# A change to a kernel

A Trainium2 kernel in raw Bass. Each change is traced through the code before it is run; then its result is given, and at the end why.

## The inputs

From the reference program:

~~~python
D_MODEL = 1024
BATCH = 1
SEQ = 256
DEPTH = 2
CHUNK = 64
N_BRANCH = 3
POOL_GROUPS = 4
POOL_GW = 128
POOL_W = POOL_GROUPS * POOL_GW
POOL_WINDOWS = (2, 4, 8, 16)
ML_HEADS = 4
ML_DH = 128
ML_W = ML_HEADS * ML_DH
CONV_W = 4
FOX_HEADS = 8
FOX_DH = 64
FOX_W = FOX_HEADS * FOX_DH
Q_BLOCK = 128
D_FF = 2816
N_EXPERTS = 8
TOP_K = 2
D_FF_EXPERT = 3584
MOE_BLOCK = 128
NORM_EPS = 1e-6
IN_SIZES = (POOL_W, ML_W, ML_W, ML_W, ML_W, ML_HEADS, ML_HEADS, FOX_W, FOX_W, FOX_W, FOX_HEADS, N_BRANCH * D_MODEL)
IN_W = sum(IN_SIZES)
N_DENSE = (DEPTH + 1) // 2
N_MOE = DEPTH // 2
DEPTH_2 = 1
HEAD_DIM = 64
RWKV_HEADS = 6
RWKV_W = RWKV_HEADS * HEAD_DIM
D_DECAY_LORA = 64
D_AAA_LORA = 64
D_GATE_LORA = 128
RWKV_SPLITS = (RWKV_W, RWKV_W, RWKV_W, D_DECAY_LORA, D_AAA_LORA, D_GATE_LORA)
RWKV_COLS = sum(RWKV_SPLITS)
GN_EPS = 64e-5
NSA_Q_HEADS = 6
NSA_KV_GROUPS = 2
NSA_Q_PER_KV = NSA_Q_HEADS // NSA_KV_GROUPS
NSA_W = NSA_Q_HEADS * HEAD_DIM
NSA_N_BRANCH = 3
CMP_LEN = 32
def setup_inputs(seed=0):
    out = dict(first_inputs(seed))
    for name, value in second_inputs(seed + 1).items():
        if name != "x":
            out[name + "_2"] = value
    return out
def setup_inputs(seed=0):
    import zlib
    import numpy as np
    out = dict(_drawn_inputs(seed))
    spreads = {}
    factors = {'ml_b_i': 64.0,
     'post_mix_norm_2': 3.577,
     'pre_ffn_norm_2': 3.566,
     'post_ffn_norm_2': 18.462,
     'rw_k_k_2': 27.071,
     'rw_k_a_2': 4.239,
     'rw_gn_w_2': 4.492,
     'rw_gn_b_2': 5.612,
     'cmp_pe_k_2': 64.0,
     'cmp_pe_v_2': 8.0,
     's5_lam_re_2': 64.0,
     's5_lam_im_2': 26.096,
     's5_log_dt_2': 27.136,
     's5_b_re_2': 37.088,
     's5_b_im_2': 36.808,
     's5_c_re_2': 35.6,
     's5_c_im_2': 36.2,
     'conv_b_2': 3.63,
     'ple_norm_2': 35.787}
    for name, (base, spread) in spreads.items():
        noise = np.random.default_rng([zlib.crc32(name.encode()), seed]).standard_normal(out[name].shape)
        drawn = base * np.exp(spread * noise) if base else spread * noise
        out[name] = __import__('jax').numpy.asarray(drawn.astype(out[name].dtype))
    for name, factor in factors.items():
        out[name] = (out[name] * factor).astype(out[name].dtype)
    return out
~~~

## The kernel

This version passes the check below. Parts that the changes do not touch are left out, as marked.

~~~python
from contextlib import ExitStack
import numpy as np
import concourse.bass as bass
from concourse import mybir
F32 = mybir.dt.float32
I32 = mybir.dt.int32
ALU = mybir.AluOpType
ACT = mybir.ActivationFunctionType
AX = mybir.AxisListType
P = 128
T = 256
TT = T // P
D = 1024
KD = D // P
SLOTS = 7
# ... lines 16 to 32 left out
N_CMP, CMP_LEN, CMP_STRIDE = 15, 32, 16
# ... lines 34 to 36 left out
class Signal:
    def __init__(self, sem):
        self.sem, self.n = sem, 0
    def on(self, ins, by=1):
        ins.then_inc(self.sem, by)
        self.n += by
        return ins
# ... lines 44 to 46 left out
    def step(self, ins, signal=None):
        s = signal or self.own
        s.on(ins)
        self.e.wait_ge(s.sem, s.n)
    def wait(self, signal, n):
        self.e.wait_ge(signal.sem, n)
class Machine:
    def __init__(self, nc, a, ctx):
        self.nc, self.a, self.ctx = nc, a, ctx
        self.names = {}
        self.slots = SLOTS - 1
        sem = lambda name: ctx.enter_context(nc.semaphore(name))
        self.slab_in = [sem(f"slab_in{i}") for i in range(SLOTS)]
        self.slabs_used = sem("slabs_used")
        self.load_in = [sem(f"load_in{i}") for i in range(6)]
# ... lines 62 to 70 left out
        self.ring = self.sb("ring", [P, SLOTS, SLAB])
        self.bank = [ctx.enter_context(nc.psum_tensor(f"bank{i}", [P, 512], F32)) for i in range(8)]
    def sb(self, name, shape, dt=F32, ctx=None):
        self.made = self.names.get(name, 0)
        self.names[name] = self.made + 1
        name = f"{name}_{self.made}" if self.made else name
        return (ctx or self.ctx).enter_context(self.nc.sbuf_tensor(name, shape, dt))
    def signals(self, n):
        got = self.pools[self.turn][self.taken:self.taken + n]
        self.taken += n
        assert len(got) == n, "more semaphores than a pool has"
        return [Signal(s) for s in got]
    def sem(self):
        return self.signals(1)[0].sem
# ... lines 85 to 90 left out
    def add_slab(self, key, src, kt, n):
        self.number[key] = len(self.plan)
        self.plan.append((src, kt, n))
    def slab_view(self, i):
        _, kt, n = self.plan[i]
        return self.ring[:, i % self.slots, 0:kt * n].rearrange("p (k n) -> p k n", k=kt)
# ... lines 97 to 112 left out
    def mm(self, pe, out, lhsT, rhs, start, stop, signal=None, **kw):
        ins = pe.matmul(out, lhsT, rhs, start=start, stop=stop, **kw)
        if signal is not None:
            signal.on(ins)
# ... lines 117 to 121 left out
    def settle(self, pe, signal):
        pe.wait_ge(signal.sem, signal.n)
        if self.owed:
            pe.sem_inc(self.slabs_used, self.owed)
# ... lines 126 to 129 left out
def plan_slabs(m):
    a = m.a
    for l in range(2):
# ... lines 133 to 136 left out
        for h in range(2):
            for b in range(3):
                m.add_slab((l, "gate", b, h), rows(w, C_GATE + b * D + h * 512, 512), KD, 512)
        for h in range(2):
            for b, name in enumerate(("w_br_pool", "w_br_ml", "w_br_fox")):
# ... lines 142 to 144 left out
        if l == 0:
            for s in range(0, D_FF, 512):
# ... lines 147 to 149 left out
                m.add_slab(("ffd", s), a["ff_w_down"][0][s:s + n, :].rearrange("(k p) n -> p k n", p=P), n // P, D)
def plan_second(m):
# ... lines 152 to 158 left out
    for s in range(0, D_FF, 512):
# ... lines 160 to 162 left out
        m.add_slab(("2d", s), a["w_down_2"][0][s:s + n, :].rearrange("(k p) n -> p k n", p=P), n // P, D)
    m.add_slab(("2", "ple"), a["w_ple_2"][0].rearrange("(k p) n -> p k n", p=P), 2, D)
    for h in range(2):
        m.add_slab(("2", "pgate", h), rows(a["w_ple_gate_2"][0], h * 512, 512), KD, 512)
PARAM_ROWS = [
    [("mix_norm_g", 0, 8), ("pool_scale", 0, 4), ("ml_conv_w", 0, 32), ("ml_norm_g", 0, 4), ("ffn_norm_g", 0, 8),
     ("mix_norm_g", 1, 8), ("pool_scale", 1, 4), ("ml_conv_w", 1, 32), ("ml_norm_g", 1, 4), ("ffn_norm_g", 1, 8),
# ... lines 170 to 183 left out
def param_source(a, name, at, n):
    if name in ("conv_w_2", "conv_b_2"):
        v = flat(a[name])
        return v[at * P:(at + n) * P].rearrange("(r p) -> r p", p=P)
    v = flat(a[name]) if at is None else flat(a[name][at])
    return v.rearrange("(r p) -> r p", p=P)
def setup(m):
    nc, a = m.nc, m.a
    m.xT = m.sb("xT", [P, KD, T])
    m.hT = m.sb("hT", [P, KD, T])
    m.ident = m.sb("ident", [P, P])
    m.ones = m.sb("ones", [P, P])
    m.pair_ones = m.sb("pair_ones", [P, P])
    m.dist = m.sb("dist", [P, 384])
    m.cmask = m.sb("cmask", [P, 384])
    m.kmask = m.sb("kmask", [P, 384])
    m.onehot = m.sb("onehot", [8, 8, P])
    m.invcnt = m.sb("invcnt", [P, 16])
    m.eps = m.sb("eps", [P, 2])
    m.rowmod = m.sb("rowmod", [P, 16])
# ... lines 204 to 216 stand in the diff
            for name, at, n in table:
                m.at[(name, at or 0)] = (t, r)
                r += n
            n_tab.append(r)
# ... lines 221 to 255 stand in the diff
                k.step(g.memset(m.eps[:, 0:1], EPS))
                k.step(g.memset(m.eps[:, 1:2], GN_EPS))
                k.step(g.memset(m.rowmod[:], 1.0))
                k.step(g.memset(m.onehot[:], 0.0))
                k.step(g.iota(iota_i[:], pattern=[[1, 16]], base=1, channel_multiplier=0))
                k.step(g.iota(m.dist[:, 0:128], pattern=[[-1, 128]], base=0, channel_multiplier=1,
# ... lines 262 to 269 stand in the diff
                                base=-64, pattern=[[1, P]], channel_multiplier=0))
                for x in (m.dist, m.cmask):
                    for c in (0, 256):
                        k.step(g.affine_select(out=x[:, c:c + P], in_=x[:, c:c + P], compare_op=ALU.is_ge, fill=BIG,
                                        base=0, pattern=[[-1, P]], channel_multiplier=1))
                for c in (0, 256):
                    k.step(g.affine_select(out=m.kmask[:, c:c + P], in_=m.kmask[:, c:c + P], compare_op=ALU.is_ge, fill=-BIG,
                                    base=0, pattern=[[1, P]], channel_multiplier=-1))
                k.step(g.affine_select(out=m.onehot[:], in_=m.onehot[:], compare_op=ALU.not_equal, fill=1.0, base=0,
                                pattern=[[-1, 8], [0, P]], channel_multiplier=1))
                k.step(g.affine_select(out=m.rowmod[:, 0:8], in_=m.rowmod[:, 0:8], compare_op=ALU.is_ge, fill=0.0, base=0,
                                       pattern=[[-16, 8]], channel_multiplier=1))
                k.step(g.affine_select(out=m.rowmod[:, 0:8], in_=m.rowmod[:, 0:8], compare_op=ALU.is_ge, fill=0.0, base=15,
                                       pattern=[[16, 8]], channel_multiplier=-1), consts)
# ... lines 284 to 318 stand in the diff
        rstd = m.sb("norm_rstd", [P, T], ctx=ctx)
        sq_ready, sum_ready, root_ready, vchain = m.signals(4)
        with nc.Block() as block:
            @block.scalar
            def _(act):
                act.activation(sq[:], src, ACT.Square).then_inc(sq_ready.sem, 1)
                act.wait_ge(sum_ready.sem, 1)
                act.activation(rstd[:], m.bank[7][:, 0:T], ACT.Sqrt, scale=1.0 / width, bias=m.eps[:, 0:1]).then_inc(root_ready.sem, 1)
            @block.tensor
            def _(pe):
                pe.wait_ge(sq_ready.sem, 1)
                for k in range(tiles):
                    m.mm(pe, m.bank[7][:, 0:T], m.ones[:], sq[:, k, :], k == 0, k == tiles - 1,
                         sum_ready if k == tiles - 1 else None)
            @block.vector
            def _(v):
                k_ = Engine(v, vchain.sem)
                v.wait_ge(root_ready.sem, 1)
                k_.step(v.reciprocal(rstd[:], rstd[:]))
                for k in range(tiles):
                    to = dst[:, k, :] if add_to is None else sq[:, k, :]
                    ins = v.scalar_tensor_tensor(out=to, in0=src[:, k, :], scalar=par(m, name, l, k), in1=rstd[:],
                                                 op0=ALU.mult, op1=ALU.mult)
# ... lines 342 to 347 stand in the diff
        m.end_block()
def projections(m, jobs, evacuate, vector_extra=None, extra=None):
    nc = m.nc
    pair_ready, pair_out = m.signals(2)
    pairs = []
    for j, (key, rhs, kt, outs) in enumerate(jobs):
        for q in range(0, len(outs), 2):
            pairs.append((j, q, key, rhs, kt, outs[q:q + 2], q + 2 >= len(outs)))
    with nc.Block() as block:
        @block.tensor
        def _(pe):
            for i, (j, q, key, rhs, kt, outs, last) in enumerate(pairs):
# ... lines 360 to 362 left out
                for h, (c, n) in enumerate(outs):
# ... lines 364 to 371 left out
        def _(v):
            for i, (j, q, key, rhs, kt, outs, last) in enumerate(pairs):
                v.wait_ge(pair_ready.sem, i + 1)
                for h, (c, n) in enumerate(outs):
                    ins = evacuate(v, j, q + h, m.bank[i % 4][0:n, h * T:(h + 1) * T])
                pair_out.on(ins)
        @block.sync
        def _(sp):
            m.prefetch(sp)
        if extra:
            extra(block)
    m.end_block()
def token_major(m, jobs):
    nc = m.nc
    ready, out = m.signals(2)
    with nc.Block() as block:
        @block.tensor
        def _(pe):
            i = 0
            for key, dst, c0, n in jobs:
                w = m.slab(pe, key)
                for t in range(TT):
                    if i >= 4:
                        pe.wait_ge(out.sem, i - 3)
                    for k in range(KD):
                        m.mm(pe, m.bank[i % 4][:, 0:n], m.hT[:, k, t * P:(t + 1) * P], w[:, k, c0:c0 + n], k == 0,
# ... lines 398 to 402 left out
        def _(v):
            i = 0
            for key, dst, c0, n in jobs:
                for t in range(TT):
                    v.wait_ge(ready.sem, i + 1)
                    out.on(v.tensor_copy(dst[:, t, :], m.bank[i % 4][:, 0:n]))
                    i += 1
        @block.sync
        def _(sp):
            m.prefetch(sp)
# ... lines 413 to 415 left out
class GateLogits:
# ... lines 417 to 419 left out
    def start(self, places, per_move=1):
        self.places, self.per_move = places, per_move
        self.made0, self.moved0 = self.made, self.moved
        self.ready, self.out = self.m.signals(2)
    def make(self, pe):
# ... lines 425 to 427 left out
        bank, c = self.places[i % len(self.places)]
        before = i // self.per_move * self.per_move + self.per_move - len(self.places)
        if before > 0 and i % self.per_move == 0:
            pe.wait_ge(self.out.sem, before)
        for k in range(KD):
            m.mm(pe, m.bank[bank][:, c:c + T], w[:, k, t * P:(t + 1) * P], m.hT[:, k, :], k == 0, k == KD - 1,
# ... lines 434 to 437 left out
    def move(self, act):
        n, i = self.per_move, self.moved - self.moved0
        act.wait_ge(self.ready.sem, i + n)
        bank, c = self.places[i % len(self.places)]
        part, at = divmod(self.moved, 8)
        act.activation(self.logits[part][:, at:at + n, :],
                       self.m.bank[bank][:, c:c + n * T].rearrange("p (c n) -> p c n", c=n), ACT.Copy).then_inc(self.out.sem, n)
        self.moved += n
def mixing(m, l):
    nc, a = m.nc, m.a
    rmsnorm(m, m.xT[:], m.hT, "mix_norm_g", l)
    with ExitStack() as ctx:
        sb = lambda name, shape: m.sb(f"{name}_{l}", shape, ctx=ctx)
# ... lines 451 to 459 left out
        with ExitStack() as c2:
            raw = m.sb(f"qk_raw_{l}", [P, 8, CONV_W - 1 + T], ctx=c2)
            wsm = m.sb(f"w_small_{l}", [P, KD, 16], ctx=c2)
            wgrp = m.sb(f"w_grp_{l}", [P, 4, P], ctx=c2)
            dT = m.sb(f"pool_d_{l}", [P, 4, T], ctx=c2)
            cs = m.sb(f"pool_cs_{l}", [P, 4, T], ctx=c2)
            def small_loads(block):
                @block.scalar
                def _(act):
                    w = a["w_in"][l]
                    act.dma_start(wsm[:, :, 0:8], rows(w, C_MLI, 8)).then_inc(m.load_in[2], 16)
# ... lines 471 to 476 stand in the diff
                if j < 3:
                    return v.tensor_copy(raw[:, (j - 1) * 4 + n, CONV_W - 1:], ps)
            projections(m, [((l, "pool"), m.hT, KD, tiles_of(4)), ((l, "mlq"), m.hT, KD, tiles_of(4)),
                            ((l, "mlk"), m.hT, KD, tiles_of(4))], put, extra=small_loads)
            token_major(m, [((l, "mlv"), mv, 0, 512)])
            def put(v, j, n, ps):
                if j == 1:
                    return v.tensor_scalar(fq[:, n, :], ps, FOX_DH ** -0.5, None, ALU.mult)
                if j < 3:
                    return v.tensor_copy((mo, fq, fk)[j][:, n, :], ps)
                to, b = ((gi, m.small[0:4, l:l + 1]), (gf, m.small[0:4, 2 + l:3 + l]), (ff, m.small[0:8, 4 + l:5 + l]))[j - 3]
                return v.tensor_scalar(to[:], ps, b, None, ALU.add)
            projections(m, [((l, "mlo"), m.hT, KD, tiles_of(4)), ((l, "fxq"), m.hT, KD, tiles_of(4)),
                            ((l, "fxk"), m.hT, KD, tiles_of(4)), (wsm, m.hT, KD, [(0, 4)]), (wsm, m.hT, KD, [(4, 4)]),
                            (wsm, m.hT, KD, [(8, 8)])], put)
# ... lines 492 to 504 left out
        projections(m, [((l, "out", h), merged, KD, tiles_of(4)) for h in range(2)],
                    lambda v, j, n, ps: v.tensor_tensor(m.xT[:, 4 * j + n, :], m.xT[:, 4 * j + n, :], ps, ALU.add))
def local_mixers(m, l, u, cs, dT, wgrp, y_pool, raw, acc, qk, mo, gi, gf, ff, gates):
    nc = m.nc
    with ExitStack() as ctx:
# ... lines 510 to 512 left out
        vchain, achain, d_ready, pool_ready, conv_ready, exp_ready, ln_ready, one_in, plus_ready = m.signals(9)
        gates.start([(6, 0), (7, 0)])
        with nc.Block() as block:
            @block.gpsimd
            def _(g):
                g.memset(one[:], 1.0).then_inc(one_in.sem, 1)
            @block.vector
            def _(v):
                k = Engine(v, vchain.sem)
                v.memset(raw[:, :, 0:CONV_W - 1], 0.0)
                for g, w in enumerate(POOL_WINDOWS):
                    k.step(v.tensor_tensor_scan(cs[:, g, :], u[:, g, :], u[:, g, :], 0.0, ALU.add, ALU.bypass))
                for g, w in enumerate(POOL_WINDOWS):
                    k.step(v.tensor_tensor(dT[:, g, w:], cs[:, g, w:], cs[:, g, 0:T - w], ALU.subtract))
                for g, w in enumerate(POOL_WINDOWS):
# ... lines 528 to 530 left out
                for g, w in enumerate(POOL_WINDOWS):
                    ins = v.tensor_tensor(dT[:, g, 0:w], dT[:, g, 0:w], u[:, g, 0:w], ALU.subtract)
                k.step(ins, d_ready)
                for tap in range(CONV_W):
                    for t in range(8):
                        w = par(m, "ml_conv_w", l, tap * 8 + t)
                        src = raw[:, t, tap:tap + T]
                        if tap == 0:
                            ins = v.tensor_scalar(acc[:, t, :], src, w, None, ALU.mult)
                        else:
                            ins = v.scalar_tensor_tensor(out=acc[:, t, :], in0=src, scalar=w, in1=acc[:, t, :],
# ... lines 542 to 550 left out
                plus_ready.on(ins)
# ... lines 552 to 580 left out
            def _(pe):
                for _ in range(2):
                    gates.make(pe)
                pe.wait_ge(d_ready.sem, 1)
                for g in range(4):
                    m.mm(pe, m.bank[g // 2][:, (g % 2) * T:(g % 2 + 1) * T], wgrp[:, g, :], dT[:, g, :], True, True,
                         pool_ready if g == 3 else None)
                for _ in range(6):
                    gates.make(pe)
            @block.sync
            def _(sp):
                m.prefetch(sp)
        m.end_block()
def mlstm(m, l, ctx, qk, mv, mo, gi, gf, y_ml, gates):
    nc = m.nc
    sb = lambda name, shape: m.sb(f"{name}_{l}", shape, ctx=ctx)
# ... lines 597 to 605 left out
    vchain, achain, stats, gt_ready, gt_out, bc_ready, e_ready, w_ready, qk_ready, p_ready, nd_ready, h_ready, sq_ready, \
        ms_ready, rs_ready, floor_ready, den_ready, head_out = m.signals(18)
# ... lines 608 to 691 left out
        def _(sp):
            m.prefetch(sp)
    m.end_block()
def attention(m, name, ctx, heads, put, gates=None, extra=None):
# ... lines 696 to 705 left out
    with nc.Block() as block:
        @block.tensor
        def _(pe):
# ... lines 709 to 722 left out
            for i in range(n):
# ... lines 724 to 733 left out
                pe.transpose(m.bank[2 + b][:, T:384], X[:, b, T:384], m.ident[:]).then_inc(pt_ready.sem, 1)
# ... lines 735 to 770 left out
        if extra:
            extra(block)
# ... lines 773 to 788 left out
        def _(sp):
            m.prefetch(sp)
    m.end_block()
def merge(m, l, ctx, ys, gates, merged):
    nc = m.nc
    tmp = m.sb(f"gated_{l}", [P, 2, T], ctx=ctx)
    br_ready, sig_ready, br_out, vchain = m.signals(4)
    order = [(hf, b, t) for hf in range(2) for b in range(3) for t in range(4)]
    with nc.Block() as block:
        @block.tensor
        def _(pe):
            for i, (hf, b, t) in enumerate(order):
# ... lines 801 to 810 left out
        def _(act):
            for g in range(len(order) // 4):
                part = gates[g // 2][:, g % 2 * 4:g % 2 * 4 + 4, :]
                act.activation(part, part, ACT.Sigmoid).then_inc(sig_ready.sem, 1)
        @block.vector
        def _(v):
            k = Engine(v, vchain.sem)
            for i, (hf, b, t) in enumerate(order):
# ... lines 819 to 825 left out
                else:
                    k.step(v.tensor_tensor(tmp[:, i % 2, :], gates[i // 8][:, i % 8, :], ps, ALU.mult), br_out)
                    k.step(v.tensor_tensor(to, to, tmp[:, i % 2, :], ALU.add))
        @block.sync
        def _(sp):
            m.prefetch(sp)
    m.end_block()
def gated_ffn(m, name, pname, l, keys, act_tile, act_tile_v, tail, extra_bufs):
    nc = m.nc
    nf = D_FF // P
    pair_ready, sig_ready, act_ready, down_done, y_ready, vchain, achain = m.signals(7)
    with ExitStack() as ctx:
# ... lines 838 to 840 left out
        sg = dict(conv=m.signals(1)[0], pair=pair_ready, sig=sig_ready, act=act_ready, down=down_done)
        with nc.Block() as block:
            @block.tensor
            def _(pe):
# ... lines 845 to 854 left out
                for f in range(nf):
                    if f >= 4:
                        pe.wait_ge(act_ready.sem, f - 3)
                    for h in range(2):
                        w = slab(h, f)
                        for k in range(KD):
                            m.mm(pe, m.bank[f % 4][:, h * T:(h + 1) * T], w[:, k, (f % 4) * P:(f % 4 + 1) * P],
                                 m.hT[:, k, :], k == 0, k == KD - 1, pair_ready if h and k == KD - 1 else None)
# ... lines 863 to 869 left out
            def _(act_e):
                k = Engine(act_e, achain.sem)
                for f in range(nf):
                    act_tile(act_e, k, f, m.bank[f % 4], gate[:, f % 2, :], bufs, sg)
# ... lines 874 to 876 left out
                for f in range(nf):
                    if f >= 4:
                        v.wait_ge(down_done.sem, f - 3)
                    act_tile_v(v, k, f, m.bank[f % 4], gate[:, f % 2, :], act[:, f % 4, :], bufs, sg)
                v.wait_ge(down_done.sem, nf)
                for q in range(4):
                    tail(v, q, m.bank[4 + q][:].rearrange("p (c n) -> p c n", c=2))
            @block.sync
            def _(sp):
# ... lines 886 to 892 stand in the diff
            act.wait_ge(sg["act"].sem, f - 1)
        act.activation(gate, bank[:, 0:T], ACT.Silu).then_inc(sg["sig"].sem, 1)
    def times_up(v, k, f, bank, gate, act, bufs, sg):
        v.wait_ge(sg["sig"].sem, f + 1)
        v.tensor_tensor(act, gate, bank[:, T:2 * T], ALU.mult).then_inc(sg["act"].sem, 1)
    def tail(v, q, ps):
        v.tensor_tensor(m.xT[:, 2 * q:2 * q + 2, :], m.xT[:, 2 * q:2 * q + 2, :], ps, ALU.add)
    gated_ffn(m, "ffn", None, 0, ("ffg", "ffu", "ffd"), silu, times_up, tail, [])
def conv_ffn(m):
    rmsnorm(m, m.xT[:], m.hT, "pre_ffn_norm_2")
# ... lines 903 to 913 left out
        for h, to in ((0, bufs[0][:, f % 2, :]), (1, bufs[1][:, 0, :])):
# ... lines 915 to 923 left out
    def tail(v, q, ps):
        v.tensor_copy(m.hT[:, 2 * q:2 * q + 2, :], ps)
    gated_ffn(m, "cffn", None, 0, ("2g", "2u", "2d"), gelu, conv, tail, [("cgate", [P, 2, T]), ("cup", [P, 1, T])])
    rmsnorm(m, m.hT[:], None, "post_ffn_norm_2", add_to=m.xT)
# ... lines 928 to 933 left out
def plan_experts(m):
    a = m.a
    for e in range(N_EXPERTS):
        for w, (b0, nb) in enumerate(WAVES):
            for key, name in (("eg", "moe_w_gate"), ("eu", "moe_w_up")):
                for q in range(KD // 2):
                    src = a[name][0, e, q * 2 * P:(q + 1) * 2 * P, b0 * P:(b0 + nb) * P]
                    m.add_slab((key, e, w, q), src.rearrange("(k p) n -> p k n", p=P), 2, nb * P)
        for w, (b0, nb) in enumerate(WAVES):
            for q in range(nb // 4):
                f = (b0 + 4 * q) * P
                m.add_slab(("ed", e, w, q), a["moe_w_down"][0, e, f:f + 4 * P, :].rearrange("(k p) n -> p k n", p=P), 4, D)
class Experts:
    def __init__(self, m, ctx):
        self.m = m
        sb = lambda name, shape, dt=F32: m.sb(f"moe_{name}", shape, dt, ctx=ctx)
        spare = m.ring[:, SLOTS - 1, :]
        self.h_tok = spare[:, 0:TT * D].rearrange("p (t n) -> p t n", t=TT)
        self.wd, self.yx = spare[:, 2 * D:3 * D], spare[:, 3 * D:4 * D]
# ... lines 953 to 966 left out
        self.actT = [sb(f"actT{w}", [P, GRP, nb, 32]) for w, (b0, nb) in enumerate(WAVES)]
# ... lines 968 to 973 left out
def moe(m):
    rmsnorm(m, m.xT[:], m.hT, "ffn_norm_g", 1)
# ... lines 976 to 980 left out
def route(m, x):
    nc, a = m.nc, m.a
    with ExitStack() as ctx:
        sb = lambda name, shape, dt=F32: m.sb(f"route_{name}", shape, dt, ctx=ctx)
# ... lines 985 to 989 left out
        vchain, gchain, consts, lg_ready, mask_ready, pos_ready, e_ready, top_ready, hturn = m.signals(9)
        with nc.Block() as block:
            @block.sync
            def _(sp):
                sp.dma_start(wr[:], a["moe_w_router"][0].rearrange("(k p) e -> p k e", p=P)).then_inc(m.load_in[3], 16)
                m.prefetch(sp)
            @block.gpsimd
            def _(g_):
                k = Engine(g_, gchain.sem)
                k.step(g_.memset(tri[:], 1.0))
                k.step(g_.affine_select(out=tri[:], in_=tri[:], compare_op=ALU.is_gt, fill=0.0, base=0,
                                        pattern=[[1, P]], channel_multiplier=-1))
                k.step(g_.iota(x.iota[:], pattern=[[1, P]], base=0, channel_multiplier=0,
                               allow_small_or_imprecise_dtypes=True), consts)
                k.step(g_.iota(x.slot[:], pattern=[[32, GRP]], base=0, channel_multiplier=1,
# ... lines 1005 to 1007 left out
                k.step(g_.iota(x.slotx[:, 0:2 * N_EXPERTS], pattern=[[0, N_EXPERTS], [P, 2]], base=CAP, channel_multiplier=1,
                               allow_small_or_imprecise_dtypes=True))
                k.step(g_.memset(x.slotx[:, N_CO - 1:N_CO], -5.0))
                for i, (pattern, base) in enumerate((([[1, 2 * N_EXPERTS]], 1), ([[1, 2 * N_EXPERTS]], 0),
                                                     ([[1, N_EXPERTS], [0, 2]], 0))):
                    k.step(g_.iota(x.ids[:, i, :], pattern=pattern, base=base, channel_multiplier=0,
# ... lines 1014 to 1016 left out
                k.step(g_.iota(x.stepf[:, 2 * N_STEPS + 1:3 * N_STEPS], pattern=[[0, N_EXTRA], [1, D_FFE // P]], base=0,
                               channel_multiplier=0, allow_small_or_imprecise_dtypes=True))
            @block.tensor
            def _(pe):
                pe.wait_ge(m.load_in[3], 16)
                for t in range(TT):
                    for k in range(KD):
                        ins = pe.matmul(m.bank[0][:, 8 * t:8 * t + 8], m.hT[:, k, t * P:(t + 1) * P], wr[:, k, :],
                                        start=(k == 0), stop=(k == KD - 1))
                ins.then_inc(lg_ready.sem, 1)
                for j in range(TT * KD):
                    t, k = divmod(j, KD)
                    pe.transpose(m.bank[1 + j // 4][:, (j % 4) * P:(j % 4 + 1) * P], m.hT[:, k, t * P:(t + 1) * P],
                                 m.ident[:]).then_inc(hturn.sem, 1)
                pe.wait_ge(mask_ready.sem, 1)
                pe.wait_ge(consts.sem, 1)
# ... lines 1033 to 1049 left out
            def _(v):
# ... lines 1051 to 1069 left out
                v.wait_ge(consts.sem, 1)
# ... lines 1071 to 1289 left out
        def _(sp):
            m.prefetch(sp)
    m.end_block()
def extra_jobs(m, x):
# ... lines 1294 to 1304 left out
    with nc.Block() as block:
        @block.sync
        def _(sp):
            m.prefetch(sp)
            src = [a[f"moe_w_{n}"][0].rearrange("e (k p) (f n) -> p e f k n", p=P, n=P) for n in ("gate", "up")]
            down = a["moe_w_down"][0].rearrange("e (f p) n -> p e f n", p=P)
            sp.sem_inc(added.sem, 1)
# ... lines 1312 to 1375 left out
def chunk_masks(m, ctx):
# ... lines 1377 to 1380 left out
    with ExitStack() as c2:
# ... lines 1382 to 1384 left out
        with nc.Block() as block:
            @block.gpsimd
            def _(g):
# ... lines 1388 to 1393 left out
                for i in range(7):
                    w = 2 ** i
                    v = blocks[:, i, :].rearrange("p (j w) -> p j w", w=w)
                    k.step(g.affine_select(out=v, in_=v, compare_op=ALU.is_ge, fill=0.0, base=0,
                                           pattern=[[-w, P // w], [0, w]], channel_multiplier=1))
                    k.step(g.affine_select(out=v, in_=v, compare_op=ALU.is_ge, fill=0.0, base=w - 1,
                                           pattern=[[w, P // w], [0, w]], channel_multiplier=-1))
                k.step(g.affine_select(out=up[:], in_=up[:], compare_op=ALU.is_gt, fill=0.0, base=0, pattern=[[1, P]],
                                       channel_multiplier=-1))
                k.step(g.affine_select(out=incl[:], in_=incl[:], compare_op=ALU.is_ge, fill=0.0, base=0, pattern=[[1, P]],
                                       channel_multiplier=-1), g_done)
# ... lines 1405 to 1415 left out
            def _(sp):
                m.prefetch(sp)
        m.end_block()
    return levels, strict, incl, reset
def rwkv(m, mixT):
    nc, a_ = m.nc, m.a
    with ExitStack() as ctx:
        sb = lambda name, shape: m.sb(f"rw_{name}", shape, ctx=ctx)
# ... lines 1424 to 1427 left out
        with ExitStack() as c2:
            raw = m.sb("rw_raw", [P, 11, 1 + T], ctx=c2)
            base = [0, 3, 6, 9]
# ... lines 1431 to 1449 left out
def rwkv_prepare(m, ctx, raw, rw, sw, av, g, t3, dc, reset):
# ... lines 1451 to 1458 left out
    with nc.Block() as block:
        @block.sync
        def _(sp):
            sp.dma_start(w2[0:64, :], a_["rw_w2_2"][0]).then_inc(m.load_in[4], 16)
            sp.dma_start(w2[64:128, :], a_["rw_a2_2"][0]).then_inc(m.load_in[4], 16)
            sp.dma_start(g2[:], a_["rw_g2_2"][0]).then_inc(m.load_in[4], 16)
            m.prefetch(sp)
        @block.vector
        def _(v):
# ... lines 1468 to 1495 left out
            for p in range(3):
                src = half(7, p) if p < 2 else half(6, 1)
# ... lines 1498 to 1528 left out
        def _(pe):
            pe.wait_ge(m.load_in[4], 48)
# ... lines 1531 to 1549 left out
def rwkv_turn(m, vch, beta, kappa, alpha, vt, bt, kt, LT, strict):
    nc = m.nc
    lt_ready, turned, out = m.signals(3)
    sets = [(src, dst, t) for src, dst in ((vch, vt), (beta, bt), (kappa, kt)) for t in range(TT)]
    with nc.Block() as block:
        @block.tensor
        def _(pe):
            head_products(m, pe, beta, alpha, 0, lt_ready)
            for i, (src, dst, t) in enumerate(sets):
                b = (4 + i) % 8
                if b < 4:
                    pe.wait_ge(out.sem, 4)
                for p in range(3):
                    ins = pe.transpose(m.bank[b][:, p * P:(p + 1) * P], src[:, p, t * P:(t + 1) * P], m.ident[:])
                ins.then_inc(turned.sem, 1)
        @block.vector
        def _(v):
            for q in range(4):
                v.wait_ge(lt_ready.sem, q + 1)
                out.on(masked_out(m, v, 0, LT, q, strict))
            for i, (src, dst, t) in enumerate(sets):
                v.wait_ge(turned.sem, i + 1)
                v.tensor_copy(dst[:, t, :], m.bank[(4 + i) % 8][:, 0:RW_W])
        @block.sync
        def _(sp):
            m.prefetch(sp)
# ... lines 1576 to 1591 left out
def rwkv_invert(m, LT, LM, PP, X, XT, levels):
    nc = m.nc
    x_in, lm_ready, p_ready, p_out, dx_ready, x_out = m.signals(6)
    b4 = lambda b: m.bank[b][:].rearrange("p (a n) -> p a n", a=4)
    with nc.Block() as block:
        @block.vector
        def _(v):
            idt = m.ident[:].rearrange("p (a n) -> p a n", a=1).broadcast_to([P, 12, P])
            v.tensor_copy(X[:], idt)
            v.tensor_copy(XT[:], idt).then_inc(x_in.sem, 1)
# ... lines 1602 to 1614 left out
        def _(pe):
            pe.wait_ge(x_in.sem, 1)
# ... lines 1617 to 1635 left out
        def _(sp):
            m.prefetch(sp)
    m.end_block()
def rwkv_products(m, alpha, beta, kappa, rho, KT, QB, QK, strict, incl):
# ... lines 1640 to 1642 left out
    with nc.Block() as block:
        @block.tensor
        def _(pe):
            for i, (keys, queries, dst, mask) in enumerate(jobs):
                if i == 2:
                    pe.wait_ge(out.sem, 4)
                head_products(m, pe, keys, queries, 4 * (i % 2), ready)
        @block.vector
        def _(v):
            for i, (keys, queries, dst, mask) in enumerate(jobs):
                for q in range(4):
                    v.wait_ge(ready.sem, 4 * i + q + 1)
                    masked_out(m, v, 4 * (i % 2), dst, q, mask).then_inc(out.sem, 1)
        @block.sync
        def _(sp):
            m.prefetch(sp)
# ... lines 1659 to 1726 left out
        def _(sp):
            m.prefetch(sp)
# ... lines 1729 to 1735 left out
        def _(pe):
            for p in range(3):
                ins = pe.matmul(m.bank[p // 2][:, (p % 2) * T:(p % 2 + 1) * T], m.pair_ones[:], O[:, p, :], start=True, stop=True)
            ins.then_inc(mean_ready.sem, 1)
            pe.wait_ge(sq_ready.sem, 1)
            for p in range(3):
                ins = pe.matmul(m.bank[2 + p // 2][:, (p % 2) * T:(p % 2 + 1) * T], m.pair_ones[:], sq[:, p, :], start=True,
                                stop=True)
            ins.then_inc(var_ready.sem, 1)
        @block.scalar
        def _(act):
            act.wait_ge(d_ready.sem, 1)
            act.activation(sq[:], O[:], ACT.Square).then_inc(sq_ready.sem, 1)
            act.wait_ge(var_ready.sem, 1)
            for p in range(3):
                ins = act.activation(sq[:, p, :], m.bank[2 + p // 2][:, (p % 2) * T:(p % 2 + 1) * T], ACT.Sqrt,
                                     scale=1.0 / HD, bias=m.eps[:, 1:2])
            ins.then_inc(root.sem, 1)
# ... lines 1754 to 1770 left out
        def _(sp):
            m.prefetch(sp)
# ... lines 1773 to 1791 left out
        sb = lambda name, shape: m.sb(name, shape, ctx=ctx)
# ... lines 1793 to 1828 left out
        def _(v):
            v.tensor_tensor(mixT[:, 3:6, :], mixT[:, 3:6, :], ob[:], ALU.add)
        @block.sync
        def _(sp):
            m.prefetch(sp)
# ... lines 1834 to 1875 left out
        def _(sp):
            m.prefetch(sp)
    m.end_block()
def nsa_constants(m, ctx, kv, gl, swap, gsel, gb):
    nc = m.nc
    gchain, c_done, sig, ready, out = m.signals(5)
    with nc.Block() as block:
        @block.gpsimd
        def _(g):
# ... lines 1885 to 1887 left out
            for base in (64, -64):
                k.step(g.affine_select(out=swap[:], in_=swap[:], compare_op=ALU.not_equal, fill=1.0, base=base,
                                       pattern=[[-1, P]], channel_multiplier=1))
            v = gsel[:].rearrange("r (p b) (h n) -> r p b h n", p=3, h=2)
            for p in range(3):
                k.step(g.affine_select(out=v[:, p], in_=v[:, p], compare_op=ALU.not_equal, fill=1.0, base=-6 * p,
                                       pattern=[[-1, 3], [-3, 2], [0, 64]], channel_multiplier=1),
                       c_done if p == 2 else None)
        @block.scalar
        def _(act):
            act.activation(gl[:], gl[:], ACT.Sigmoid).then_inc(sig.sem, 1)
        @block.tensor
        def _(pe):
            pe.wait_ge(c_done.sem, 1)
            for j in range(4):
                pe.matmul(m.bank[j // 2][:, (j % 2) * T:(j % 2 + 1) * T], swap[:], kv[:, j, :], start=True, stop=True)\
                    .then_inc(ready.sem, 1)
            pe.wait_ge(sig.sem, 1)
            for j in range(9):
                pe.matmul(m.bank[2 + j // 2][:, (j % 2) * T:(j % 2 + 1) * T], gsel[:, j, :], gl[:], start=True, stop=True)\
                    .then_inc(ready.sem, 1)
        @block.vector
        def _(v):
            v.wait_ge(ready.sem, 13)
            for b in range(2):
                v.tensor_copy(kv[:, 4 + 2 * b:6 + 2 * b, :], m.bank[b][:].rearrange("p (a n) -> p a n", a=2))
            for b in range(4):
                v.tensor_copy(gb[:, 2 * b:2 * b + 2, :], m.bank[2 + b][:].rearrange("p (a n) -> p a n", a=2))
            v.tensor_copy(gb[:, 8, :], m.bank[6][:, 0:T])
        @block.sync
        def _(sp):
            m.prefetch(sp)
    m.end_block()
def nsa_compressed(m, ctx, q, kv, gb, mixT):
    nc, a = m.nc, m.a
    nm = CMP_LEN // 2
    sb = lambda name, shape: m.sb(f"cmp_{name}", shape, ctx=ctx)
# ... lines 1925 to 1937 left out
    with nc.Block() as block:
        @block.sync
        def _(sp):
            for i, x in enumerate("kv"):
                sp.dma_start(w1[i][:], a[f"cmp_w1_{x}_2"][0].rearrange("(m p) h -> p m h", p=P)).then_inc(w_in.sem, 16)
                sp.dma_start(w2[i][:], a[f"cmp_w2_{x}_2"][0]).then_inc(w_in.sem, 16)
            m.prefetch(sp)
        @block.gpsimd
        def _(g):
            k = Engine(g, gchain.sem)
            k.step(g.iota(dist[:], pattern=[[P, TT], [-CMP_STRIDE, N_CMP]], base=-(CMP_LEN - 1), channel_multiplier=1,
                          allow_small_or_imprecise_dtypes=True), d_ready)
            k.step(g.memset(mask[:], 1.0))
            k.step(g.affine_select(out=dist[:], in_=dist[:], compare_op=ALU.is_ge, fill=BIG, base=-(CMP_LEN - 1),
                                   pattern=[[P, TT], [-CMP_STRIDE, N_CMP]], channel_multiplier=1))
            k.step(g.affine_select(out=mask[:], in_=mask[:], compare_op=ALU.is_ge, fill=0.0, base=-(CMP_LEN - 1),
                                   pattern=[[P, TT], [-CMP_STRIDE, N_CMP]], channel_multiplier=1), c_done)
        @block.vector
        def _(v):
            k = Engine(v, vchain.sem)
            for x in range(2):
                name = ("cmp_pe_k_2", "cmp_pe_v_2")[x]
                for g in range(2):
                    for e in range(2):
                        rows_ = slice(64 * e, 64 * e + 64)
                        src = kv[rows_, x + (0 if g == e else 4), :].rearrange("p (n c e) -> p n c e", c=8, e=2)
# ... lines 1964 to 1999 left out
        def _(act):
            act.wait_ge(h_ready.sem, 1)
            act.activation(hid[:, :, 0:N_CMP], m.bank[0][:, 0:64].rearrange("p (a n) -> p a n", a=4)[:, :, 0:N_CMP],
                           ACT.Gelu_apprx_tanh).then_inc(hid_ready.sem, 1)
            act.wait_ge(s_in.sem, 1)
            act.activation(S[:, :, 0:N_CMP], S[:, :, 0:N_CMP], ACT.Exp).then_inc(x_ready.sem, 1)
# ... lines 2006 to 2046 left out
class S5:
    def __init__(self, m, ctx, us, mixT):
        self.m, self.us, self.mixT = m, us, mixT
        sb = lambda name, shape: m.sb(f"s5_{name}", shape, ctx=ctx)
# ... lines 2051 to 2056 left out
        self.table = m.ring[:, SLOTS - 1, :].rearrange("p (a t n) -> p a t n", a=2, t=NT)
    def prepare(self):
# ... lines 2059 to 2063 left out
        with ExitStack() as ctx:
# ... lines 2065 to 2072 left out
            with nc.Block() as block:
                @block.sync
                def _(sp):
                    sp.dma_start(ldt[:], a["s5_log_dt_2"][0:1, :].broadcast_to([P, S5_G])).then_inc(dt_in.sem, 16)
# ... lines 2077 to 2085 left out
                def _(g):
                    k = Engine(g, gchain.sem)
                    k.step(g.memset(gm[:], 1.0))
                    k.step(g.memset(gm[0:64, 1:2], 0.0))
                    k.step(g.memset(gm[64:128, 0:1], 0.0))
                    k.step(g.iota(tcol[:], pattern=[[1, T]], base=0, channel_multiplier=0,
                                  allow_small_or_imprecise_dtypes=True), c_done)
# ... lines 2093 to 2179 left out
    def scan(self):
        m, us, mixT, NT, BT, CT, wglu = self.m, self.us, self.mixT, self.NT, self.BT, self.CT, self.wglu
        nc = m.nc
        with ExitStack() as ctx:
# ... lines 2184 to 2189 left out
            with nc.Block() as block:
# ... lines 2191 to 2250 left out
                def _(g):
                    for t in range(NT):
# ... lines 2253 to 2256 left out
                        g.tensor_tensor(post[:, b, 2, :], z[:, b, 0, :], self.table[:, 0, t, :], ALU.mult).then_inc(gchain.sem, 1)
                        g.wait_ge(gchain.sem, t + 1)
                        g.tensor_tensor(post[:, b, 3, :], z[:, b, 1, :], self.table[:, 1, t, :], ALU.mult).then_inc(g_ready.sem, 1)
                @block.scalar
                def _(act):
                    for t in range(NT):
                        act.activation(self.table[:, :, t, :], self.table[:, :, t, :], ACT.Sin, scale=2.0 * PI_INSIDE).then_inc(trig.sem, 1)
                    act.wait_ge(y_in.sem, 1)
                    act.activation(us[:], gl[:], ACT.Gelu_apprx_tanh).then_inc(gelu.sem, 1)
                    act.wait_ge(glu_ready.sem, 1)
                    act.activation(gl[:], m.bank[3][:].rearrange("p (a n) -> p a n", a=2), ACT.Sigmoid).then_inc(sg_ready.sem, 1)
                @block.sync
                def _(sp):
                    m.prefetch(sp)
# ... lines 2271 to 2275 left out
        k.step(v.scalar_tensor_tensor(out=x, in0=t, scalar=-part, in1=x, op0=ALU.mult, op1=ALU.add))
    k.step(v.tensor_scalar(x, x, PI_INSIDE, -PI_INSIDE, ALU.min, ALU.max), signal)
def ple(m):
    nc, a = m.nc, m.a
    with ExitStack() as ctx:
# ... lines 2281 to 2284 left out
        p_in, turned = m.signals(2)
        with nc.Block() as block:
            @block.sync
            def _(sp):
                sp.dma_start(pin[:], a["p_2"][0, 0].rearrange("(t p) d -> p t d", p=P)).then_inc(p_in.sem, 16)
                m.prefetch(sp)
            @block.tensor
            def _(pe):
                pe.wait_ge(p_in.sem, 16)
                for k in range(PLE // P):
                    for t in range(TT):
                        ins = pe.transpose(m.bank[0][:, k * T + t * P:k * T + (t + 1) * P], pin[:, t, k * P:(k + 1) * P], m.ident[:])
                ins.then_inc(turned.sem, 1)
            @block.vector
            def _(v):
                v.wait_ge(turned.sem, 1)
                v.tensor_copy(pT[:], m.bank[0][:].rearrange("p (k n) -> p k n", k=2))
# ... lines 2302 to 2309 left out
            def _(act):
                act.activation(g[:], g[:], ACT.Sigmoid).then_inc(sig_ready.sem, 1)
            @block.vector
            def _(v):
                k = Engine(v, vchain.sem)
                v.wait_ge(sig_ready.sem, 1)
                k.step(v.tensor_tensor(e[:], e[:], g[:], ALU.mult))
                v.tensor_tensor(m.xT[:], m.xT[:], e[:], ALU.add)
            @block.sync
            def _(sp):
                m.clear_last(sp)
# ... lines 2321 to 2342 left out
def finish(m):
    nc, a = m.nc, m.a
    with ExitStack() as ctx:
        y = m.sb("y_out", [P, TT, D], ctx=ctx)
        turned, copied, stored = m.signals(3)
        with nc.Block() as block:
            @block.tensor
            def _(pe):
                for j in range(TT * KD):
                    t, k = divmod(j, KD)
                    pe.transpose(m.bank[j // 4][:, (j % 4) * P:(j % 4 + 1) * P], m.xT[:, k, t * P:(t + 1) * P],
                                 m.ident[:]).then_inc(turned.sem, 1)
            @block.vector
            def _(v):
                for q in range(4):
                    v.wait_ge(turned.sem, 4 * q + 4)
                    v.tensor_copy(y[:, q // 2, (q % 2) * 512:(q % 2 + 1) * 512], m.bank[q][:]).then_inc(copied.sem, 1)
            @block.sync
            def _(sp):
                out = a["out"][0].rearrange("(t p) d -> p t d", p=P)
                for t in range(TT):
                    sp.wait_ge(copied.sem, 2 * t + 2)
                    sp.dma_start(out[:, t, :], y[:, t, :]).then_inc(stored.sem, 16)
                sp.wait_ge(stored.sem, 16 * TT)
# ... lines 2367 to 2379 left out
~~~

## The check

Each version is built for the chip and then run in the instruction-level simulator with its race detector on. The run must end, and the outputs must be finite and agree with the reference within bounds. A version can fail by a data race, a semaphore race, a deadlock, NaN or inf, wrong values, a read of memory that it has not written, or a refusal by the build. The simulator fills memory that was never written with NaN and refuses most reads of bytes that still belong to an earlier tile. The race detector takes semaphore waits and drains, with what follows from them, as order. Queue order serves between TensorE's matmuls and transposes, except in the row-tile case below; on another engine it does not order a compute instruction's write after an earlier compute instruction's read, whatever the distance. It also counts as data races, when nothing orders them, two engines on one PSUM bank and 32-partition quadrant, reads included; two matmuls from different row tiles of one tiling mode into one bank and quadrant; and two Pool instructions in which different Q7 cores both read or both write the same 16 partitions, the cores being counted from each operand's start partition. A wait on an engine's compute instruction covers its earlier compute instructions. Most reads of SBUF or PSUM bytes last written under another tensor's name are refused, padding included.

## Change 1, to the kernel above

~~~diff
--- before.py
+++ after.py
@@ -204,13 +204,12 @@
     m.param = m.sb("param", [P, 4, P])
     m.small = m.sb("small", [8, 8])
     m.rbias = m.sb("rbias", [P, 8])
-    m.zeros = m.sb("zeros", [P, P])
+    m.ptab = ptab = m.ring[:, SLOTS - 1, 0:4 * P].rearrange("p (t n) -> p t n", t=4)
     m.at = {}
     with ExitStack() as ctx:
         xin = m.sb("xin", [P, TT, D], ctx=ctx)
-        ptab = m.sb("ptab", [P, 4, P], ctx=ctx)
         iota_i = m.sb("iota_i", [P, 16], I32, ctx=ctx)
-        chain, consts, x_in, p_in, t_done, v_done = m.signals(6)
+        chain, consts, t_done, v_done = m.signals(4)
         n_tab = []
         for t, table in enumerate(PARAM_ROWS):
             r = 0
@@ -221,35 +220,21 @@
         with nc.Block() as block:
             @block.sync
             def _(sp):
-                sp.dma_start(xin[:], a["x"][0].rearrange("(t p) d -> p t d", p=P)).then_inc(m.load_in[0], 16)
+                for t in range(TT):
+                    sp.dma_start(xin[:, t, :], a["x"][0, t * P:(t + 1) * P, :]).then_inc(m.load_in[5 * t], 16)
                 m.issue(sp, m.slots)
             @block.scalar
             def _(act):
-                n = 0
                 act.wait_ge(consts.sem, 1)
-                for t, table in enumerate(PARAM_ROWS):
-                    r = 0
-                    for name, at, k in table:
-                        act.dma_start(ptab[r:r + k, t, :], param_source(a, name, at, k)).then_inc(m.load_in[1], 16)
-                        r += k
-                        n += 16
-                for l in range(2):
-                    act.dma_start(m.small[0:4, l:l + 1], a["ml_b_i"][l:l + 1, :].rearrange("a h -> h a")).then_inc(m.load_in[1], 16)
-                    act.dma_start(m.small[0:4, 2 + l:3 + l], a["ml_b_f"][l:l + 1, :].rearrange("a h -> h a")).then_inc(m.load_in[1], 16)
-                    act.dma_start(m.small[0:8, 4 + l:5 + l], a["fox_b_f"][l:l + 1, :].rearrange("a h -> h a")).then_inc(m.load_in[1], 16)
-                    n += 48
-                act.dma_start(m.rbias[:], a["moe_b_router"][0:1, :].broadcast_to([P, 8])).then_inc(m.load_in[1], 16)
-                n += 16
-                act.wait_ge(m.load_in[1], n)
-                act.wait_ge(m.load_in[0], 16)
-                act.sem_inc(x_in.sem, 1)
+                m.table_rows = load_table(m, act, 0)
             @block.gpsimd
             def _(g):
                 k = Engine(g, chain.sem)
-                k.step(g.memset(ptab[:], 0.0), consts)
+                k.step(g.memset(ptab, 0.0), consts)
                 k.step(g.memset(m.ident[:], 0.0))
+                k.step(g.affine_select(out=m.ident[:], in_=m.ident[:], compare_op=ALU.not_equal, fill=1.0, base=0,
+                                       pattern=[[-1, P]], channel_multiplier=1), consts)
                 k.step(g.memset(m.ones[:], 1.0))
-                k.step(g.memset(m.zeros[:], 0.0))
                 k.step(g.memset(m.pair_ones[:], 1.0))
                 k.step(g.memset(m.cmask[:], 0.0))
                 k.step(g.memset(m.kmask[:], 0.0))
@@ -262,8 +247,6 @@
                               allow_small_or_imprecise_dtypes=True))
                 k.step(g.iota(m.dist[:, 128:384], pattern=[[-1, 256]], base=128, channel_multiplier=1,
                        allow_small_or_imprecise_dtypes=True))
-                k.step(g.affine_select(out=m.ident[:], in_=m.ident[:], compare_op=ALU.not_equal, fill=1.0, base=0,
-                                       pattern=[[-1, P]], channel_multiplier=1))
                 k.step(g.affine_select(out=m.pair_ones[0:64, :], in_=m.pair_ones[0:64, :], compare_op=ALU.is_ge, fill=0.0,
                                 base=63, pattern=[[-1, P]], channel_multiplier=0))
                 k.step(g.affine_select(out=m.pair_ones[64:128, :], in_=m.pair_ones[64:128, :], compare_op=ALU.is_ge, fill=0.0,
@@ -284,35 +267,62 @@
             @block.tensor
             def _(pe):
                 pe.wait_ge(consts.sem, 2)
-                pe.wait_ge(x_in.sem, 1)
-                for t in range(4):
-                    ins = pe.transpose(m.bank[0][:, t * P:(t + 1) * P], ptab[:, t, :], m.ident[:])
-                    t_done.on(ins)
                 for t in range(TT):
+                    pe.wait_ge(m.load_in[5 * t], 16)
                     for k in range(KD):
                         j = t * KD + k
                         ins = pe.transpose(m.bank[1 + j // 4][:, (j % 4) * P:(j % 4 + 1) * P],
                                            xin[:, t, k * P:(k + 1) * P], m.ident[:])
                         t_done.on(ins)
+                pe.wait_ge(m.load_in[1], 16 * m.table_rows)
+                t_done.on(pe.transpose(m.bank[0][:, 0:P], ptab[:, 0, :], m.ident[:]))
             @block.vector
             def _(v):
                 k = Engine(v, v_done.sem)
-                v.wait_ge(t_done.sem, 4)
-                v.tensor_copy(m.param[:], m.bank[0][:].rearrange("p (t r) -> p t r", t=4))
                 for j in range(4):
-                    v.wait_ge(t_done.sem, 4 + 4 * (j + 1))
+                    v.wait_ge(t_done.sem, 4 * (j + 1))
                     t, c = j // 2, (j % 2) * 4
                     v.tensor_copy(m.xT[:, c:c + 4, t * P:(t + 1) * P],
                                   m.bank[1 + j][:].rearrange("p (k n) -> p k n", k=4))
-                v.wait_ge(consts.sem, 2)
+                v.wait_ge(t_done.sem, 17)
+                v.tensor_copy(m.param[:, 0, :], m.bank[0][:, 0:P])
+                v.wait_ge(consts.sem, 3)
                 k.step(v.tensor_copy(m.invcnt[:], iota_i[:]))
                 k.step(v.reciprocal(m.invcnt[:], m.invcnt[:]))
                 k.step(v.tensor_reduce(m.rowmod[:, 8:10], m.rowmod[:, 0:8].rearrange("p (a b) -> p b a", b=2), AX.X, ALU.add))
         m.end_block()
+def load_table(m, act, t):
+    r = 0
+    for name, at, k in PARAM_ROWS[t]:
+        act.dma_start(m.ptab[r:r + k, t, :], param_source(m.a, name, at, k)).then_inc(m.load_in[1], 16)
+        r += k
+    return len(PARAM_ROWS[t])
+def load_rest(m, act):
+    a = m.a
+    for l in range(2):
+        act.dma_start(m.small[0:4, l:l + 1], a["ml_b_i"][l:l + 1, :].rearrange("a h -> h a")).then_inc(m.load_in[0], 16)
+        act.dma_start(m.small[0:4, 2 + l:3 + l], a["ml_b_f"][l:l + 1, :].rearrange("a h -> h a")).then_inc(m.load_in[0], 16)
+        act.dma_start(m.small[0:8, 4 + l:5 + l], a["fox_b_f"][l:l + 1, :].rearrange("a h -> h a")).then_inc(m.load_in[0], 16)
+    for t in range(1, 4):
+        m.table_rows += load_table(m, act, t)
+    act.dma_start(m.rbias[:], a["moe_b_router"][0:1, :].broadcast_to([P, 8])).then_inc(m.load_in[1], 16)
+    act.wait_ge(m.load_in[0], 16 * 7)
+def turn_rest(m, block):
+    turned, = m.signals(1)
+    @block.tensor
+    def _(pe):
+        pe.wait_ge(m.load_in[1], 16 * (m.table_rows + 1))
+        for t in range(1, 4):
+            ins = pe.transpose(m.bank[0][:, t * P:(t + 1) * P], m.ptab[:, t, :], m.ident[:])
+        ins.then_inc(turned.sem, 1)
+    @block.vector
+    def _(v):
+        v.wait_ge(turned.sem, 1)
+        v.tensor_copy(m.param[:, 1:4, :], m.bank[0][:, P:4 * P].rearrange("p (t r) -> p t r", t=3))
 def par(m, name, at=0, j=0, n=1):
     t, r = m.at[(name, at)]
     return m.param[:, t, r + j:r + j + n]
-def rmsnorm(m, src, dst, name, l=0, tmp=None, add_to=None, tiles=KD, width=D):
+def rmsnorm(m, src, dst, name, l=0, tmp=None, add_to=None, tiles=KD, width=D, extra=None):
     nc = m.nc
     with ExitStack() as ctx:
         sq = m.sb("norm_sq", [P, tiles, T], ctx=ctx)
@@ -342,6 +352,8 @@
                     if add_to is not None:
                         k_.step(ins)
                         v.tensor_tensor(add_to[:, k, :], add_to[:, k, :], sq[:, k, :], ALU.add)
+            if extra:
+                extra(m, block)
             @block.sync
             def _(sp):
                 m.prefetch(sp)
@@ -471,6 +483,8 @@
                     act.dma_start(wsm[:, :, 8:16], rows(w, C_FXF, 8)).then_inc(m.load_in[2], 16)
                     act.dma_start(wgrp[:], a["pool_w_grp"][l].rearrange("g c d -> c g d")).then_inc(m.load_in[2], 16)
                     act.wait_ge(m.load_in[2], 48 * (l + 1))
+                    if l == 0:
+                        load_rest(m, act)
             def put(v, j, n, ps):
                 if j == 0:
                     return v.tensor_copy(u[:, n, :], ps)
@@ -886,7 +900,7 @@
                 m.prefetch(sp)
         m.end_block()
 def dense_ffn(m):
-    rmsnorm(m, m.xT[:], m.hT, "ffn_norm_g", 0)
+    rmsnorm(m, m.xT[:], m.hT, "ffn_norm_g", 0, extra=turn_rest)
     def silu(act, k, f, bank, gate, bufs, sg):
         act.wait_ge(sg["pair"].sem, f + 1)
         if f >= 2:
~~~

### Trace

1. Hunks in order.
 - setup allocations: `m.zeros` and the tensor `ptab` go. `m.ptab` becomes a view of ring slot 6, floats 0 to 511. Signals drop from 6 to 4.
 - setup loads: x comes in two DMAs on `load_in[0]` and `load_in[5]`; act loads table 0 only, on `load_in[1]`.
 - Pool: the `ident` select moves up and signals `consts`.
 - PE: x transposes into banks 1 to 4 come first, then table 0 into bank 0. The vector counts follow.
 - New `load_table`, `load_rest` and `turn_rest`; `rmsnorm` gains `extra`.
 - `small_loads` calls `load_rest` when l is 0; `dense_ffn` passes `extra=turn_rest`.

2. Does ring slot 6 collide with the slab stream? `SLOTS = 7` and `self.slots = SLOTS - 1` give 6. `slab_view` takes `i % self.slots`, so slots 0 to 5, and `m.issue(sp, m.slots)` issues six slabs. The other printed users of slot 6 are `Experts` and `S5`. `moe` starts with layer 1's ffn norm and `S5` belongs to the second model, both after `dense_ffn`. The bodies of `issue` and `prefetch` are left out. The 512 floats fit: `Experts` takes up to 4*D = 4096 in the same slot.

3. Bytes of `m.ptab` under their name: the Pool memset of the whole view writes them as part of `ring`, and PE reads them as `ring`. Rows a table does not fill stay 0, so the transposes meet no NaN. Act waits `consts` at 1 before its first DMA, which orders the memset before every row load, the later ones included.

4. Counts of `consts`: the ptab memset makes it 1, the ident select 2, the last rowmod select 3. Each `step` also waits, so Pool runs them one by one. PE waits 2, which covers `ident`'s memset and select. The vector's `v.wait_ge(consts.sem, 3)` covers `iota_i` and `rowmod`. A vector wait left at 2 would have been a race; it was raised.

5. The setup transposes. For t=0 PE waits `load_in[0]` at 16, then j=0..7 fill banks 1 and 2. For t=1 it waits `load_in[5]` at 16, then j=8..15 fill banks 3 and 4. `t_done` reaches 16; table 0 makes it 17. Vector trip j=0 waits 4 and reads bank 1 while PE may write bank 2. Trip j=2 waits 12, with t=1 and c=0, from bank 3. Trip j=3 waits 16 and reads bank 4. Then 17 covers bank 0. The removed act waits on both loads are replaced by PE waiting on them itself. A DMA increments by 16 and only the full 16 means its data landed, as the Trainium skill's DMA page states; x half 0 and half 1 have separate semaphores, so one cannot fill the other's count.

6. `load_in[1]` in setup: act issues n0 row DMAs, each adding 16, and PE waits `16 * m.table_rows` with table_rows = n0. All n0 must land, since nothing else increments it yet. The scalar body stands above the tensor body, so the attribute exists when PE's is built.

7. Could `load_in[5]` be used elsewhere with an absolute count? `[P]` loads printed use indices 2 (mixing), 3 (router) and 4 (`rwkv_prepare`); index 5 appears nowhere in the printed lines. Left-out lines could hold a use, and likewise a use of `m.zeros`; neither can be judged.

8. Who reads `m.param` before tables 1 to 3 are turned? Layer 0 mixing reads `mix_norm_g`, `ml_conv_w` and the like at layer 0, all in the first row list, and `m.at` gives t=0 for them. `ffn_norm_g` at 0 is also t=0, so the very norm that carries `turn_rest` reads only column block 0. The vector wrote that block in setup. The first printed need of other tables, outside layer 0, comes later.

9. `m.small`: first read in the second `put`, jobs 3 to 5, in the third block of that mixing. `load_rest` runs in the first `projections` block. `load_in[0]` stands at 16 from x; six DMAs bring it to 112, and `act.wait_ge(m.load_in[0], 16 * 7)` asks 112. The block's end carries that on, the same route by which `wsm` reaches PE. Setup's wait at 16 was met before these increments were issued, since PE held its block open until then.

10. `m.rbias` and the rest of `ptab`: `table_rows` grows by the three other lists; the one for rbias is the `+ 1` in PE's wait. PE waits `16 * (m.table_rows + 1)`, the grand total, so partial completions of different DMAs cannot satisfy it early. `mixing(0)` must be built before `dense_ffn`, which the data flow requires. `route` reads rbias blocks later.

11. `turn_rest` in the norm block. PE first does the sum matmuls in bank 7, then the transposes to bank 0, columns 128 to 511. Act reads bank 7 only. The vector waits `turned` at 1, set by the last transpose; matmuls complete in program order per the Trainium skill's TensorE page, so all three have landed. The copy has shape [128, 3, 128] on both sides. No cycle: `load_in[1]` needs only DMAs issued earlier. Signals taken: 4+1, where `mlstm` takes 18 in its own `m.signals` call alone.

12. A second `@block.tensor` and `@block.vector` now stand in one Block. Does the builder accept that? The Trainium skill does not say, and no printed block clearly does it. If bodies are appended, the order is that of step 11. If it kept only one body per engine the version would fail; nothing printed shows that.

13. Operands: fp32 DMAs into SBUF from the act queue, Pool memset on SBUF, PE fp32 transposes with a ring view as input. The vector reads one PSUM input. All are legal, and SBUF use shrinks.

14. Weighing: no ordering or count fault is found. The riskiest new access is PE's deferred read of `m.ptab` in `turn_rest`, closed by `pe.wait_ge(m.load_in[1], 16 * (m.table_rows + 1))`. What remains is doubt over repeated engine bodies and unseen users of `m.zeros`, `load_in[5]` or slot 6. The forecast is a pass.

Verdict before the run: it passes the check (chance of passing: 83 in 100).

### Result

The version passed the check. It also gave the right result on a Trainium2 chip.

## Why change 1 passed

A near version failed with a semaphore race:

~~~text
SemaphoreRace: PE (I-148) waits for semaphore $108 load_in0 >= 16, which can be met by SP (I-52) (incremented it to 16) and also by SP (I-53) (incremented it to 32): on hardware the wait may pass after either.
~~~

From that version to this one:

~~~diff
--- before.py
+++ after.py
@@ -205,5 +205,4 @@
     m.small = m.sb("small", [8, 8])
     m.rbias = m.sb("rbias", [P, 8])
-    m.zeros = m.sb("zeros", [P, P])
     m.ptab = ptab = m.ring[:, SLOTS - 1, 0:4 * P].rearrange("p (t n) -> p t n", t=4)
     m.at = {}
@@ -223,5 +222,5 @@
             def _(sp):
                 for t in range(TT):
-                    sp.dma_start(xin[:, t, :], a["x"][0, t * P:(t + 1) * P, :]).then_inc(m.load_in[0], 16)
+                    sp.dma_start(xin[:, t, :], a["x"][0, t * P:(t + 1) * P, :]).then_inc(m.load_in[5 * t], 16)
                 m.issue(sp, m.slots)
             @block.scalar
@@ -237,5 +236,4 @@
                                        pattern=[[-1, P]], channel_multiplier=1), consts)
                 k.step(g.memset(m.ones[:], 1.0))
-                k.step(g.memset(m.zeros[:], 0.0))
                 k.step(g.memset(m.pair_ones[:], 1.0))
                 k.step(g.memset(m.cmask[:], 0.0))
@@ -271,5 +269,5 @@
                 pe.wait_ge(consts.sem, 2)
                 for t in range(TT):
-                    pe.wait_ge(m.load_in[0], 16 * (t + 1))
+                    pe.wait_ge(m.load_in[5 * t], 16)
                     for k in range(KD):
                         j = t * KD + k
@@ -309,5 +307,5 @@
         m.table_rows += load_table(m, act, t)
     act.dma_start(m.rbias[:], a["moe_b_router"][0:1, :].broadcast_to([P, 8])).then_inc(m.load_in[1], 16)
-    act.wait_ge(m.load_in[0], 16 * (TT + 6))
+    act.wait_ge(m.load_in[0], 16 * 7)
 def turn_rest(m, block):
     turned, = m.signals(1)
~~~

The easiest place to break was the split of x into two DMAs with PE waiting on each half. With `m.load_in[5 * t]`, t=0 uses `load_in[0]` and t=1 uses `load_in[5]`. Each gets one DMA of 16 during setup, so `pe.wait_ge(m.load_in[5 * t], 16)` can be met only by the half that PE is about to transpose.

The near version put both DMAs on `m.load_in[0]` and waited for `16 * (t + 1)`. Its message names PE's wait for `load_in0 >= 16`, which SP's I-52 (to 16) or I-53 (to 32) can meet. The Trainium skill's DMA page gives the chip side: the engines finish independently, and two DMAs in flight on one semaphore can fill each other's counts, so 16 does not prove that the first half landed. PE could then transpose partitions of `xin` that the first half has not yet filled.

The later count agrees: x leaves `load_in[0]` at 16, six bias DMAs add 96, and `act.wait_ge(m.load_in[0], 16 * 7)` asks 112, the full total. `load_in[1]` is likewise waited for at full totals: `16 * m.table_rows` before any further DMA is issued on it, then `16 * (m.table_rows + 1)`. The two removals of `m.zeros` have no part in the race.

The trace in hindsight. The forecast was right, and step 5 decided it: "x half 0 and half 1 have separate semaphores, so one cannot fill the other's count". Step 9 miscounts in "in the third block of that mixing": with the block of the opening `rmsnorm`, the second group of projections is at least the fourth, which leaves the ordering intact. Its 16 + 96 = 112 is right. Steps 2 and 7 left unseen lines open: the bodies of `issue` and `prefetch`, and other uses of slot 6, `load_in[5]` or `m.zeros`. Step 12 left repeated engine bodies open. The pass shows that the builder accepts them and that no unseen use breaks this version.

To carry over. When one load is split into several DMAs so that a consumer can start on the first part, check that no partial count on a shared semaphore is waited for while an increment it leaves out is ordered neither after the wait nor after the increments it counts, and that any later total on it counts exactly the DMAs left on it.
